# A change to a kernel

A Trainium2 kernel in Tile. Each change is traced through the code before it is run; then its result is given, and at the end why.

## The inputs

From the reference program:

~~~python
D_MODEL = 1024
BATCH = 1
SEQ = 1024
DEPTH = 1
DEC_BATCH = 8
DEC_SEQ = 4
PAST_LEN = 8192
PAGE_SIZE = 128
HEAD_DIM = 64
N_HEADS = D_MODEL // 128
N_KV_HEADS = 2
Q_GROUP = N_HEADS // N_KV_HEADS
WINDOW = 128
ATTN_WIDTH = N_HEADS * HEAD_DIM
KV_WIDTH = N_KV_HEADS * HEAD_DIM
SSM_WIDTH = D_MODEL // 2
GROUP_CH = 16
SSM_GROUPS = SSM_WIDTH // GROUP_CH
SSM_STATE = 64
D_FF = 4 * D_MODEL
IN_COLS = ATTN_WIDTH + 2 * KV_WIDTH + SSM_WIDTH + 2 * D_MODEL
EPS = 1e-6
DT_MIN = 0.001
DT_MAX = 0.1
NEG_INF = -1e30
kernel_name = "gated_s5_swa_sink_hybrid_step"
_drawn_inputs = setup_inputs
def setup_inputs(seed: int = 0) -> dict:
    key = jax.random.key(seed)
    ks = jax.random.split(key, 32)
    f32 = jnp.float32
    nrm = lambda k, shape, s: jax.random.normal(k, shape, f32) * s
    rows = min(WINDOW, PAST_LEN)
    L, G, P, GC = DEPTH, SSM_GROUPS, SSM_STATE, GROUP_CH
    n_idx = jnp.arange(P, dtype=f32)
    return {
        'x_prompt': nrm(ks[0], (BATCH, SEQ, D_MODEL), 1.0),
        'x_sample': nrm(ks[1], (DEC_BATCH, DEC_SEQ, D_MODEL), 1.0),
        'cache_k': nrm(ks[2], (L, DEC_BATCH, rows, N_KV_HEADS, HEAD_DIM), 1.0),
        'cache_v': nrm(ks[3], (L, DEC_BATCH, rows, N_KV_HEADS, HEAD_DIM), 1.0),
        'state_ssm_re': nrm(ks[4], (L, DEC_BATCH, G, P), 0.5),
        'state_ssm_im': nrm(ks[5], (L, DEC_BATCH, G, P), 0.5),
        'norm1_g': 1.0 + nrm(ks[6], (L, D_MODEL), 0.02),
        'w_in': nrm(ks[7], (L, D_MODEL, IN_COLS), D_MODEL ** -0.5),
        'b_gate': nrm(ks[8], (L, 2 * D_MODEL), 0.01),
        'q_norm_g': 1.0 + nrm(ks[9], (L, HEAD_DIM), 0.02),
        'k_norm_g': 1.0 + nrm(ks[10], (L, HEAD_DIM), 0.02),
        'attn_sinks': nrm(ks[11], (L, N_HEADS), 0.5),
        'lam_re': -0.5 + nrm(ks[12], (L, G, P), 0.01),
        'lam_im': math.pi * n_idx + nrm(ks[13], (L, G, P), 0.01),
        'log_step': jax.random.uniform(ks[14], (L, G), f32, math.log(DT_MIN), math.log(DT_MAX)),
        'b_re': nrm(ks[15], (L, G, P, GC), (2 * GC) ** -0.5),
        'b_im': nrm(ks[16], (L, G, P, GC), (2 * GC) ** -0.5),
        'c_re': nrm(ks[17], (L, G, GC, P), P ** -0.5),
        'c_im': nrm(ks[18], (L, G, GC, P), P ** -0.5),
        'd_skip': nrm(ks[19], (L, SSM_WIDTH), 1.0),
        'w_glu': nrm(ks[20], (L, SSM_WIDTH, SSM_WIDTH), SSM_WIDTH ** -0.5),
        'b_glu': nrm(ks[21], (L, SSM_WIDTH), 0.01),
        'w_attn_o': nrm(ks[22], (L, ATTN_WIDTH, D_MODEL), ATTN_WIDTH ** -0.5),
        'w_ssm_o': nrm(ks[23], (L, SSM_WIDTH, D_MODEL), SSM_WIDTH ** -0.5),
        'w_out': nrm(ks[24], (L, D_MODEL, D_MODEL), D_MODEL ** -0.5),
        'norm2_g': 1.0 + nrm(ks[25], (L, D_MODEL), 0.02),
        'w_up': nrm(ks[26], (L, D_MODEL, D_FF), D_MODEL ** -0.5),
        'w_down': nrm(ks[27], (L, D_FF, D_MODEL), D_FF ** -0.5),
    }
def setup_inputs(seed=0):
    import zlib
    import numpy as np
    out = dict(_drawn_inputs(seed))
    spreads = {}
    factors = {'b_gate': 27.57,
     'q_norm_g': 8.0,
     'attn_sinks': 26.107,
     'lam_re': 16.419,
     'b_glu': 58.028,
     'norm2_g': 3.163}
    for name, (base, spread) in spreads.items():
        noise = np.random.default_rng([zlib.crc32(name.encode()), seed]).standard_normal(out[name].shape)
        drawn = base * np.exp(spread * noise) if base else spread * noise
        out[name] = __import__('jax').numpy.asarray(drawn.astype(out[name].dtype))
    for name, factor in factors.items():
        out[name] = (out[name] * factor).astype(out[name].dtype)
    return out
~~~

## The kernel

This version passes the check below. Parts that the changes do not touch are left out, as marked.

~~~python
import math
from contextlib import ExitStack
import numpy as np
import concourse.bacc as bacc
import concourse.bass as bass
import concourse.tile as tile
from concourse import bass_utils, mybir
from concourse._compat import with_exitstack
F32 = mybir.dt.float32
F32R = mybir.dt.float32r
I32 = mybir.dt.int32
AF = mybir.ActivationFunctionType
# ... lines 13 to 15 left out
D = 1024
SEQ = 1024
NB = 8
NS = 4
T = SEQ + NB * NS
CH = T // 3
# ... lines 22 to 24 left out
NH = 8
NG = 32
P = 128
# ... lines 28 to 30 left out
TH = T // 2
# ... lines 32 to 50 left out
def trunk_kernel(ctx, tc, xt, wts, wff, pp_d, cp_d, g1_d, abias, sbias, ckt, cvr, ck_tail, cv_tail,
                 yt, kp, vp, hpr, kc_o, vc_o, kn_o, vn_o, hsr, hsi):
    nc = tc.nc
    mm_ = nc.tensor.matmul
    V = nc.vector
    A = nc.scalar
    G = nc.gpsimd
    chunks = [slice(c * CH, (c + 1) * CH) for c in range(3)]
    cpool = ctx.enter_context(tc.tile_pool(name="cpool", bufs=1))
    apool = ctx.enter_context(tc.tile_pool(name="apool", bufs=1))
    tpool = ctx.enter_context(tc.tile_pool(name="tpool", bufs=3))
    wpool = ctx.enter_context(tc.tile_pool(name="wpool", bufs=2))
    dpool = ctx.enter_context(tc.tile_pool(name="dpool", bufs=1, space=DRAM))
    def newT(name):
        return tpool.tile([P, T], F32, tag="T", name=name)
    def newT2(name, dt=F32):
        return tpool.tile([P, T], dt, tag="T2", name=name)
    g1 = cpool.tile([P, 8], F32, name="g1")
    nc.sync.dma_start(g1, g1_d)
    last = [None]
    def pin(d, after=True):
        if after and last[0]:
            tc.add_manual_dep(
                d.ins, last[0],
                mybir.DependencyInfo(mybir.DependencyClass.NoSync, mybir.DependencyReason.DATA),
                reason="load order",
            )
        last[0] = d.ins.name
    def follow(x, *names):
        for n in names:
            tc.add_manual_dep(
                x.ins, n,
                mybir.DependencyInfo(mybir.DependencyClass.NoSync, mybir.DependencyReason.DATA),
                reason="issue order",
            )
        return x.ins.name
    def in_turn(xs, *names):
        for x in xs:
            names = (follow(x, *names),)
# ... lines 90 to 94 left out
    def load_part(w, a, b, chain=True):
        (u, raw), whi, wlo = w
        s = slice(a, b)
        pin(nc.sync.dma_start(raw[:, s], wts[u, :, s]), chain)
        A.copy(whi[:, s], raw[:, s])
        V.tensor_sub(wlo[:, s], raw[:, s], whi[:, s].bitcast(F32))
    def load_unit(u, ahead=3000):
        w = open_unit(u)
        with tc.high_priority(offset=ahead):
            load_part(w, 0, 1024, not ahead)
# ... lines 105 to 107 left out
    def mm3(out, b, a, s, first, last):
        (wh, wl), (ah, al) = b, a
        mm_(out, wh, ah[:, s], start=first, stop=False)
        mm_(out, wh, al[:, s], start=False, stop=False)
        mm_(out, wl, ah[:, s], start=False, stop=last)
    def gemm_k(blocks, acts, ps):
        n = len(blocks)
        for i in range(n):
            for c in range(3):
                mm3(ps[c][:, :CH], blocks[i], acts[i], chunks[c], i == 0, i == n - 1)
    def gemm_c(blocks, acts, ps, c):
        n = len(blocks)
        for i in range(n):
            mm3(ps[:, :CH], blocks[i], acts[i], chunks[c], i == 0, i == n - 1)
    def rsqrt(pool, a, shape, tag):
        yi = pool.tile(shape, I32, tag="rs_i", name=f"{tag}_i")
        y = pool.tile(shape, F32, tag="rs_y", name=f"{tag}_y")
        t = pool.tile(shape, F32, tag="rs_t", name=f"{tag}_t")
        V.tensor_scalar(yi, a.bitcast(I32), 1, None, ALU.logical_shift_right)
        V.tensor_scalar(yi, yi, -1.0, 1597463007.0, ALU.mult, ALU.add)
        for it in range(3):
            src = yi.bitcast(F32) if it == 0 else y
            V.tensor_mul(t, src, src)
# ... lines 131 to 141 stand in the diff
        V.tensor_scalar(a[:32, 8:9], ss[:32, 8:9], EPS, None, ALU.add)
        y = rsqrt(pool, a, [P, 9], name)
        yh = pool.tile([P, 9], F32R, tag="rs_yh", name=f"{name}_yh")
        yl = pool.tile([P, 9], F32, tag="rs_yl", name=f"{name}_yl")
        V.tensor_copy(yh, y)
        V.tensor_sub(yl, y, yh.bitcast(F32))
        for d, v in zip(diag, (yh.bitcast(F32), yl)):
            V.tensor_mul(
                d[:, 0:SEQ].rearrange("p (b t) -> p b t", t=P),
                ident.unsqueeze(1).to_broadcast([P, 8, P]), v[:, 0:8].unsqueeze(2).to_broadcast([P, 8, P]),
            )
            V.tensor_scalar(d[:, SEQ:], ident[:, 0:32], v[:, 8:9], None, ALU.mult)
        for c in range(3):
            pb = new_ps(f"{name}_pb")
            for i, d in enumerate(diag):
                mm_(pb[:, :CH], ones1, d[:, chunks[c]], start=(i == 0), stop=(i == 1))
            A.copy(r[:, chunks[c]], pb[:, :CH])
# ... lines 159 to 164 left out
    x2_d = dpool.tile([8, P, T], F32, name="x2_d")
    h_d = dpool.tile([7, P, 16, TH], F32, name="h_d")
    t4_d = dpool.tile([4, P, TH], F32, name="t4_d")
    psx = ctx.enter_context(ExitStack())
    pp1 = psx.enter_context(tc.tile_pool(name="ps", bufs=3, space=PSUM))
    with ExitStack() as ph1:
        def mmt(name):
            return pp1.tile([P, 512], F32, tag="mm", name=name)
        def msa(name):
            return pp1.tile([P, 512], F32, tag="sa", bufs=2, name=name)
        def msb(name):
            return pp1.tile([P, 512], F32, tag="sb", bufs=2, name=name)
        def msc(name):
            return pp1.tile([P, 512], F32, tag="sc", bufs=1, name=name)
        phs = ExitStack()
        sp = phs.enter_context(tc.tile_pool(name="ssm", bufs=1))
# ... lines 181 to 183 left out
        for k in range(8):
            xr = newT(f"xr{k}") if k % 2 == 0 else newT2(f"xr{k}")
            g = g1[:, k : k + 1]
            for s in chunks if k == 0 else (slice(0, T),):
                pin(nc.sync.dma_start(xr[:, s], xt[k, :, s]))
                A.activation(hi8[:, k, s], xr[:, s], AF.Copy, scale=g)
                V.scalar_tensor_tensor(lo8[:, k, s], xr[:, s], g, hi8[:, k, s].bitcast(F32),
                                       ALU.mult, ALU.subtract)
# ... lines 192 to 196 left out
            xrs.append(xr)
        w2 = (
            (U_IN + 2, sp.tile([P, 1152], F32, tag="ut", bufs=2, name="wraw2")[:, :1024]),
            sp.tile([P, 1024], F32R, tag="wint", bufs=2, name="whi2"),
            sp.tile([P, 1024], F32R, tag="wint", bufs=2, name="wlo2"),
        )
        load_part(w2, 0, 1024)
        w01 = [w[1:] for w in w01] + [w2[1:], load_unit(U_IN + 3, ahead=0)]
        def sum_squares(acc, acc2):
            for k, xr in enumerate(xrs):
# ... lines 207 to 210 left out
                else:
                    A.activation(xr if k else acc, xr, AF.Square)
                    if k:
                        V.tensor_add(acc, acc, xr)
            V.tensor_add(acc, acc, acc2)
        cp = cpool.tile([P, CPW], F32, name="cp")
        pin(nc.sync.dma_start(cp, cp_d))
        def C(n, a=0, b=None):
            lo, hi = CP[n]
            return cp[:, lo + a : (hi if b is None else lo + b)]
        ident = C("ident")
        ones1 = cpool.tile([P, P], F32R, name="ones1")
        V.tensor_scalar(ones1, ident, 0.0, 1.0, ALU.mult, ALU.add)
        def evac_r(ps, dst, c):
            with tc.high_priority(offset=3000):
                V.tensor_mul(dst[:, chunks[c]], ps[:, :CH], r1[:, chunks[c]])
        def z_tile(m, dst):
            w = load_unit(U_IN + m)
            for c in range(3):
                ps = mmt(f"z{m}_{c}")
                gemm_c([blk(w, k) for k in range(8)], xacts, ps, c)
                evac_r(ps, dst, c)
        bh = cpool.tile([P, 20], F32, name="bh")
        def gate_tile(m):
            gs = newT2(f"gs{m}")
            z_tile(10 + m, gs)
            A.activation(gs, gs, AF.Tanh, bias=bh[:, m : m + 1], scale=0.5)
            nc.sync.dma_start(g_d[m], gs)
        with phs:
# ... lines 240 to 248 left out
            acc = sp.tile([P, 1152], F32, tag="wt2", name="ssq1")[:, :T]
            acc2 = sp.tile([P, 8, 136], F32, tag="yb", name="ssq1b").rearrange("p a b -> p (a b)")[:, :T]
            diag1 = [newT2(f"diag1{i}", F32R) for i in range(2)]
            sum_squares(acc, acc2)
            def by_time(ap, c=None):
                if c is None:
                    return ap[:, 0:SEQ].rearrange("p (j i) -> p j i", i=8)
                nt = CH if c < 2 else SEQ - 2 * CH
                return ap[:, c * CH : c * CH + nt].rearrange("p (j i) -> p j i", i=8)
            def u_tile(q, ps, scaled):
                un = (newT2 if scaled else newT)(f"un{q}")
                unv = un[:, 0:SEQ].rearrange("p (i j) -> p j i", i=8)
                with tc.high_priority(offset=3000):
                    for c in range(3):
                        nt = CH if c < 2 else SEQ - 2 * CH
                        j0 = c * CH // 8
                        o = unv[:, j0 : j0 + nt // 8, :]
                        pv = ps[c][:, :nt].rearrange("p (j i) -> p j i", i=8)
                        if scaled:
                            V.tensor_mul(o, pv, by_time(r1, c))
                        else:
                            A.copy(o, pv)
                    if scaled:
                        V.tensor_mul(un[:, SEQ:], ps[2][:, SEQ - 2 * CH : CH], r1[:, SEQ:])
                    else:
                        A.copy(un[:, SEQ:], ps[2][:, SEQ - 2 * CH : CH])
                return un
            u0 = [mmt(f"u0_{c}") for c in range(3)]
            u1 = [msa("u1_0"), msa("u1_1"), msc("u1_2")]
            for k in range(8):
                for ps, w in ((u0, w01[0]), (u1, w01[1])):
                    for c in range(3):
# ... lines 281 to 287 stand in the diff
            step = small([P, W])
            A.activation(step, Q("lst"), AF.Exp)
            lrs = small([P, W])
            V.tensor_mul(lrs, Q("lamr"), step)
            mag = small([P, W])
            A.activation(mag, lrs, AF.Exp)
            m8 = small([P, W])
            A.activation(m8, lrs, AF.Exp, scale=8.0)
            th = small([P, 2, W])
            V.tensor_mul(th[:, 0, :], Q("lami"), step)
            MAGIC = 12582912.0
            c1 = 6.28125
            c2 = float(np.float32(np.float64(2 * math.pi - 6.28125) // 2.0**-20 * 2.0**-20))
            c3 = float(np.float32(2 * math.pi - 6.28125 - c2))
            tn = small([P, W])
            def reduce2pi(a, n):
                V.tensor_scalar(n, a, 1.0 / (2 * math.pi), MAGIC, ALU.mult, ALU.add)
                V.tensor_scalar(n, n, -MAGIC, None, ALU.add)
                for cc in (c1, c2, c3):
                    V.scalar_tensor_tensor(a, n, -cc, a, ALU.mult, ALU.add)
            reduce2pi(th[:, 0, :], tn)
            V.tensor_scalar(th[:, 1, :], th[:, 0, :], 8.0, None, ALU.mult)
# ... lines 310 to 312 left out
            V.tensor_scalar(hx, thf, 0.5, None, ALU.mult)
# ... lines 314 to 318 left out
            V.tensor_scalar(sn, z, 1.0 / f(13), None, ALU.mult)
            V.tensor_scalar(cs, z, -1.0 / f(14), None, ALU.mult)
            for kk in (11, 9, 7, 5, 3):
                V.scalar_tensor_tensor(sn, sn, (-1.0) ** ((kk - 1) // 2) / f(kk), z, ALU.add, ALU.mult)
            for kk in (12, 10, 8, 6, 4, 2):
                V.scalar_tensor_tensor(cs, cs, (-1.0) ** (kk // 2) / f(kk), z, ALU.add, ALU.mult)
            V.scalar_tensor_tensor(sn, sn, 1.0, hx, ALU.add, ALU.mult)
            V.tensor_scalar(cs, cs, 1.0, None, ALU.add)
            sin2 = hx.rearrange("p (a g) -> p a g", a=2)
            cos2 = z.rearrange("p (a g) -> p a g", a=2)
            V.scalar_tensor_tensor(hx, sn, 2.0, cs, ALU.mult, ALU.mult)
            V.scalar_tensor_tensor(z, sn, -2.0, sn, ALU.mult, ALU.mult)
            V.tensor_scalar(z, z, 1.0, None, ALU.add)
# ... lines 332 to 351 left out
            def powers(E, t12, xr_, xi_, w, steps):
                for base, n in steps:
                    o = slice(base + 1, base + 1 + n)
# ... lines 355 to 363 left out
            G.tensor_scalar(Q("c2"), Q("c2"), -1.0, None, ALU.mult)
# ... lines 365 to 446 left out
            def stage1(q):
# ... lines 448 to 464 left out
                for h in range(2):
                    pt = msb(f"wtp{q}{h}")
# ... lines 467 to 516 left out
            def stage2(q, ut, s1o):
# ... lines 518 to 523 left out
                for hb in range(2):
                    pv = [msa(f"pv{q}{hb}{ri}") for ri in range(2)]
# ... lines 526 to 591 left out
            def u_full(q):
                ps = []
# ... lines 594 to 623 left out
        ap_ = qp.enter_context(tc.tile_pool(name="attn", bufs=1))
        q4 = ap_.tile([P, 4, T], F32, name="q4")
        kt = ap_.tile([P, T], F32, name="kt")
# ... lines 627 to 662 left out
        for c in range(3):
            pt = msb(f"rqp{c}")
# ... lines 665 to 674 left out
        for t_ in (4, 0, 1, 2, 3):
            z = kt if t_ == 4 else q4[:, t_, :]
            for c in range(3):
# ... lines 678 to 681 left out
                V.scalar_tensor_tensor(z[:, s], z[:, s], C("kg") if t_ == 4 else qg8, pb[:, :CH],
                                       ALU.mult, ALU.mult)
        nc.sync.dma_start(kp, kt[:, SEQ - WIN : SEQ])
        nc.sync.dma_start(vp, vt[:, SEQ - WIN : SEQ])
        nc.sync.dma_start(kn_o, kt[:, SEQ:])
        nc.sync.dma_start(vn_o, vt[:, SEQ:])
        vtok = ap_.tile([P, 8, P], F32, name="vtok")
        vnew = ap_.tile([32, P], F32, name="vnew")
        for c in range(3):
            pt = msb(f"vtp{c}")
            for b in range(4 * c, min(4 * c + 4, 9)):
                n = P if b < 8 else T - 1024
                nc.tensor.transpose(pt[:n, (b - 4 * c) * P : (b - 4 * c + 1) * P],
                                    vt[:, b * P : b * P + n], ident)
            if c < 2:
                A.copy(vtok[:, 4 * c : 4 * c + 4, :], pt.rearrange("p (b d) -> p b d", d=P))
            else:
                A.copy(vnew, pt[:32, :P])
        def sink_terms(mx, sk, n, name):
            nm = ap_.tile([P, n], F32, tag=f"nm{n}", bufs=2, name=f"nm{name}")
            V.tensor_scalar(nm, mx, -1.0, None, ALU.mult)
            es = ap_.tile([P, n], F32, tag=f"es{n}", bufs=2, name=f"es{name}")
            V.tensor_add(es, sk, nm)
            A.activation(es, es, AF.Exp)
            return nm, es
        sa_read = []
        def attn_scores(b):
# ... lines 709 to 711 left out
            st = ap_.tile([P, NH, 256], F32, tag="st", bufs=2, name=f"st{b}")
            mx = ap_.tile([P, NH], F32, tag="mx", bufs=2, name=f"mx{b}")
            ss = ap_.tile([P, NH], F32, tag="ss", bufs=2, name=f"ss{b}")
            for mp in range(2):
                mms = []
                pst = [msa(f"sc{b}{mp}{h}") for h in range(2)]
                for m2 in range(2):
                    m = 2 * mp + m2
                    for h in (1, 0):
                        hs_ = slice(64 * h, 64 * h + 64)
                        mms.append(mm_(pst[h][:, m2 * 256 : m2 * 256 + nk], q4[hs_, m, b * P : b * P + P],
                                       kt[hs_, k0 : k0 + nk], start=True, stop=True))
                in_turn(mms, *sa_read)
                for m2 in range(2):
                    for h in range(2):
                        hd = 4 * h + 2 * mp + m2
                        rd = V.tensor_tensor_reduce(
                            st[:, hd, :nk], pst[h][:, m2 * 256 : m2 * 256 + nk], ab[:, hd, bo : bo + nk],
                            1.0, C("sink", hd, hd + 1), ALU.add, ALU.max, mx[:, hd : hd + 1],
                        )
                sa_read[:] = [rd.ins.name]
            nm, es = sink_terms(mx, C("sink"), NH, f"{b}")
            for hd in range(NH):
                A.activation(st[:, hd, :nk], st[:, hd, :nk], AF.Exp, bias=nm[:, hd : hd + 1],
                             accum_out=ss[:, hd : hd + 1])
            return nk, st, ss, es
        def attn_out(b, nk, st, ss, es):
            V.tensor_add(ss, ss, es)
            V.reciprocal(ss, ss)
            for hd in range(NH):
                V.tensor_scalar(st[:, hd, :nk], st[:, hd, :nk], ss[:, hd : hd + 1], None, ALU.mult)
            pts = []
            for kb in range(nk // P):
                for h in range(2):
                    pt = msb(f"pt{b}{h}{kb}")
                    for m in range(4):
                        nc.tensor.transpose(pt[:, m * P : (m + 1) * P],
                                            st[:, 4 * h + m, kb * P : (kb + 1) * P], ident)
                    ptt = ap_.tile([P, 512], F32, tag="ptt", bufs=4, name=f"ptt{b}{h}{kb}")
                    cp_ = A.copy(ptt, pt)
                    pts.append((h, kb, ptt))
            po = msc(f"po{b}")
            mms = []
            nkb = nk // P
            for h, kb, ptt in reversed(pts):
                vb = (b - 1 + kb) if b else 0
                mms.append(mm_(po[64 * h : 64 * h + 64, :], vtok[:, vb, 64 * h : 64 * h + 64], ptt,
# ... lines 759 to 829 stand in the diff
        alo = apool.tile([P, 8, T], F32R, tag="Alo", name="a_lo")
        sacts = [(ahi[:, q, :], alo[:, q, :]) for q in range(4)]
        aacts = [(ahi[:, 4 + q, :], alo[:, 4 + q, :]) for q in range(4)]
        def split(hi, lo, src):
            A.copy(hi, src)
            V.tensor_sub(lo, src, hi.bitcast(F32))
        def nat(ap):
            return ap[:, 0:SEQ].rearrange("p (j i) -> p j i", i=8)
        def perm(ap):
            return ap[:, 0:SEQ].rearrange("p (i j) -> p j i", i=8)
        for q in range(4):
            gr = newT2(f"gr{q}")
# ... lines 842 to 844 left out
            split(h_[:, SEQ:], l_[:, SEQ:], gr[:, SEQ:])
        wg = None
        for m in range(4):
            if m % 2 == 0:
                wg = load_unit(U_GLU + m // 2)
            gr = newT2(f"gr2{m}")
            nc.sync.dma_start(gr, y_d[m])
            th = newT2(f"gth{m}")
            for c in range(3):
                ps = mmt(f"glu{m}_{c}")
                gemm_c([blk(wg, (m % 2) * 4 + k) for k in range(4)], aacts, ps, c)
                A.activation(th[:, chunks[c]], ps[:, :CH], AF.Tanh, bias=bh[:, 16 + m : 17 + m], scale=0.25)
            V.scalar_tensor_tensor(nat(th), nat(th), 1.0, perm(gr), ALU.add, ALU.mult)
            V.scalar_tensor_tensor(th[:, SEQ:], th[:, SEQ:], 1.0, gr[:, SEQ:], ALU.add, ALU.mult)
            split(*sacts[m], th)
        for m in range(4):
            split(ahi[:, 4 + m, :SEQ], alo[:, 4 + m, :SEQ], q4[:, m, :SEQ])
        split(ahi[:, 4:, SEQ:], alo[:, 4:, SEQ:], q4[:, :, SEQ:])
        qp.close()
    with ExitStack() as ph2:
        accp = ph2.enter_context(tc.tile_pool(name="accp", bufs=1))
        _mi = [0]
        def mmt2(name):
            i = _mi[0]
            _mi[0] += 1
            tag, n = (("mm", 3), ("sa", 2), ("mm", 3), ("sb", 2), ("mm", 3), ("sa", 2), ("sb", 2))[i % 7]
            return pp1.tile([P, 512], F32, tag=tag, bufs=n, name=name)
        def mst2(name):
            return pp1.tile([P, 512], F32, tag="sc", bufs=1, name=name)
        fwp = ph2.enter_context(tc.tile_pool(name="fwp", bufs=1))
        _wn = [0]
        raws = {}
        def prep_sums(u, pool, ahead=4000):
            with tc.high_priority(offset=ahead):
                def raw(i, held):
                    n = f"f{u}_{i}"
                    if held and pool is not None:
                        return pool.tile([P, 512], F32, tag="wh", bufs=4, name=n)
                    return fwp.tile([P, 512], F32, tag="wr", bufs=7, name=n)
# ... lines 884 to 892 left out
        def split_w(u, i, tags, ahead=4000):
            with tc.high_priority(offset=ahead):
# ... lines 895 to 897 left out
                w = (accp if tag[0] == "a" else wpool).tile([P, 2, 512], F32R, tag=tag, name=f"fw{u}_{i}")
                A.copy(w[:, 0], x)
                V.tensor_sub(w[:, 1], x, w[:, 0].bitcast(F32))
            return w
        with ExitStack() as phs:
            mxp = phs.enter_context(tc.tile_pool(name="mix", bufs=1))
            mhi = mxp.tile([P, 8, T], F32R, name="m_hi")
            mlo = mxp.tile([P, 8, T], F32R, name="m_lo")
            def ssm_o(m, w, early=False):
                ts_ = newT2(f"ts{m}")
                nc.sync.dma_start(ts_, g_d[8 + m])
                for c in range(3):
                    ps = pp1.tile([P, 512], F32, tag="mm", name=f"so{m}_{c}") if early else mmt2(f"so{m}_{c}")
# ... lines 911 to 914 left out
            def attn_o(m, w, ts_):
                ta = newT(f"ta{m}")
                nc.sync.dma_start(ta, g_d[m])
                for c in range(3):
                    s = chunks[c]
                    ps = mmt2(f"ao{m}_{c}")
# ... lines 921 to 950 left out
            sacc = newT2("ssq2")
            g2n = cpool.tile([P, 8], F32, name="g2n")
            V.tensor_scalar(g2n, C("g2"), -1.0, None, ALU.mult)
            SA = {0: 0, 6: 1, 3: 2, 1: 3}
            def fill(hi, lo, src, scale=None):
                if scale is None:
                    A.copy(hi, src)
                    V.tensor_sub(lo, src, hi.bitcast(F32))
                else:
                    A.activation(hi, src, AF.Copy, scale=scale)
                    V.scalar_tensor_tensor(lo, src, scale, hi.bitcast(F32), ALU.mult, ALU.subtract)
            def fill_a(r, j, src, scale=None):
                fill(sa_hi[:, SA[r], j], sa_lo[:, SA[r], j], src, scale)
            xbs = []
            for i, m in enumerate((0, 4, 1, 5, 2, 6, 3, 7)):
                j = m % 4
                w = load_unit(U_OUT + m)
                if m < 4:
                    x2 = xa = newT(f"x2_{m}")
                    q1 = newT(f"q1_{j}")
                else:
                    x2 = xb = accp.tile([P, T], F32, tag=f"a{j}", name=f"x2_{m}")
                    xbs.append(xb)
                nc.sync.dma_start(x2, xt[m])
                sq = newT2(f"sq2{m}") if i else sacc
# ... lines 976 to 978 left out
                for c in range(3):
                    s = chunks[c]
                    if i:
                        gemm_c([blk(w, k) for k in range(8)], macts, pss[c], c)
                    V.tensor_add(x2[:, s], x2[:, s], pss[c][:, :CH])
                    A.activation(sq[:, s], x2[:, s], AF.Square)
                    if i:
                        G.tensor_add(sacc[:, s], sacc[:, s], sq[:, s])
                nc.sync.dma_start(x2_d[m], x2)
                ga, gb, gan = C("g2", j, j + 1), C("g2", 4 + j, 5 + j), g2n[:, j : j + 1]
                t1, b22 = q1[:, :TH], q1[:, TH:]
                if m < 4:
                    fill_a(0, j, xa[:, :TH], ga)
                    G.tensor_add(t1, xa[:, :TH], xa[:, TH:])
                    fill_a(6, j, t1, ga)
                else:
                    q2 = newT2(f"q2_{j}")
                    t2, t3 = q2[:, :TH], q2[:, TH:]
                    with tc.high_priority(offset=40):
                        A.activation(b22, xb[:, TH:], AF.Copy, scale=gb)
                        V.scalar_tensor_tensor(t2, t1, gan, b22, ALU.mult, ALU.add)
                        fill_a(3, j, t2)
                    V.scalar_tensor_tensor(t3, xa[:, TH:], gan, b22, ALU.mult, ALU.add)
                    fill_a(1, j, t3)
                    V.scalar_tensor_tensor(t2, xb[:, :TH], gb, t2, ALU.mult, ALU.add)
# ... lines 1004 to 1007 left out
        with ExitStack() as phs:
            fp_ = phs.enter_context(tc.tile_pool(name="fpool", bufs=1))
            pp2 = phs.enter_context(tc.tile_pool(name="ps2", bufs=1, space=PSUM))
            sb_ = fp_.tile([P, 3, 2, 4, TH], F32R, name="slot_b")
            slots = [(sa_hi[:, SA[r]], sa_lo[:, SA[r]]) if r in SA else None for r in range(7)]
            for i, r in enumerate((2, 4, 5)):
                slots[r] = (sb_[:, i, 0], sb_[:, i, 1])
            def psd(tag, name):
                return pp2.tile([P, 2, 512], F32, tag=tag, name=name)
            def tmp(name):
                return fp_.tile([P, 2, TH], F32, tag="tm", bufs=3, name=name)
            def product(ps, w, r, start):
                ah, al = slots[r]
                for j in range(4):
                    wh, wl = [w[:, i, j * P : (j + 1) * P] for i in range(2)]
                    for c in range(2):
                        s = slice(c * TQ, (c + 1) * TQ)
                        o = ps[:, c, :TQ]
                        k = dict(skip_group_check=not start)
                        mm_(o, wh, ah[:, j, s], start=start and j == 0, stop=False, **k)
                        mm_(o, wh, al[:, j, s], start=False, stop=False, **k)
                        mm_(o, wl, ah[:, j, s], start=False, stop=j == 3, **k)
            def pv(ps):
                return ps[:, :, :TQ]
            def hv(ap):
                return ap.rearrange("p (c t) -> p c t", c=2)
            def quads(ta, tb):
# ... lines 1035 to 1046 stand in the diff
                    if item:
# ... lines 1048 to 1066 stand in the diff
                def ev(r, x):
                    if r == 0:
                        out(A.copy, c11, x)
                    elif r == 3:
                        out(A.copy, c21, x)
                    elif r == 6:
                        out(A.copy, c22, x)
                        out(A.copy, c12, x)
                    elif r == 1:
                        out(V.tensor_sub, c22, c22, x)
                    elif r == 2:
                        out(V.tensor_add, c11, c11, x)
                    elif r == 4:
# ... lines 1080 to 1082 left out
                def end():
                    for h in (h0, h1):
                        V.scalar_tensor_tensor(h, h, 0.0, r2, ALU.max, ALU.mult)
                        A.activation(h, h, AF.Square)
                    qc, qd = tmp(f"hc{p}"), tmp(f"hd{p}")
                    t1, t3, t2, t4 = qc[:, 0], qc[:, 1], qd[:, 0], qd[:, 1]
                    b11, b12, b21, b22 = h0[:, :TH], h0[:, TH:], h1[:, :TH], h1[:, TH:]
                    G.tensor_add(t1, b11, b12)
                    G.tensor_sub(t3, b22, b12)
                    G.tensor_sub(t2, b22, t1)
                    G.tensor_add(t4, t2, b21)
                    for r, x in enumerate((b11, t3, b21, t2, t4, b22, t1)):
                        nc.sync.dma_start(h_d[r, :, p, :], x)
# ... lines 1096 to 1120 stand in the diff
                    for r in rs:
                        hi, lo = slots[r]
                        for j in (0, 2):
                            s = slice(j, j + 2)
                            i = _sn[0] % 5
                            _sn[0] += 1
                            st = tmp(f"st{g}_{r}{j}") if i < 3 else newT2(f"st{g}_{r}{j}").rearrange(
                                "p (a t) -> p a t", a=2)
                            nc.sync.dma_start(st, h_d[r, :, 4 * g + j : 4 * g + j + 2, :])
                            A.copy(hi[:, s], st)
                            V.tensor_sub(lo[:, s], st, hi[:, s].bitcast(F32))
# ... lines 1132 to 1143 stand in the diff
                    out(V.tensor_tensor, c, c, x, op)
                    if final and g == 3:
                        s = slice(h * TH, (h + 1) * TH)
                        nc.sync.dma_start(yt[2 * mp + m, :, s], (y0, y1)[m][:, s])
                def ev(r, x):
                    if r == 0:
                        acc(c11, x, ALU.add, final=False)
                    elif r == 3:
                        acc(c21, x, ALU.subtract, final=False)
                    elif r == 6:
                        acc(c22, x, ALU.add, final=False)
                        acc(c12, x, ALU.subtract, final=False)
                    elif r == 1:
                        acc(c22, x, ALU.subtract, 1, 1)
                    elif r == 2:
                        acc(c11, x, ALU.add, 0, 0)
                    elif r == 4:
                        acc(c21, x, ALU.add, 1, 0)
                    else:
                        acc(c12, x, ALU.add, 0, 1)
                return dict(u=F_DN + n, ev=ev)
            for n in range(17):
                cur = None
                if n < 16:
                    cur = down_item(n)
                    if n % 4 == 0:
                        load_slots(n // 4, (0, 3, 6))
                    prep_sums(F_DN + n, fp_)
# ... lines 1172 to 1177 stand in the diff
    b = xs.reshape(NB, NS, D).transpose(1, 0, 2).reshape(NB * NS, D)
    return np.ascontiguousarray(np.concatenate([a, b], 0).T).reshape(8, P, T)
def _tiles(w, kt):
    k, n = w.shape
    return w.reshape(kt, P, n // P, P).transpose(2, 1, 0, 3)
def _head_order():
    idx = []
    for m in range(4):
        for h in (m, m + 4):
            idx.extend(range(h * HD, h * HD + HD))
    return np.array(idx)
def _pack_weights(w_in, w_glu, w_attn_o, w_ssm_o, w_out, w_up, w_down):
    ho = _head_order()
# ... lines 1191 to 1194 left out
    parts.append(_tiles(w_glu, 4).reshape(2, 2, P, 512).transpose(0, 2, 1, 3).reshape(2, P, 1024))
    wo = np.stack([_tiles(w, 4).reshape(4, 2, P, 512).transpose(0, 2, 1, 3) for w in (w_ssm_o, w_attn_o[ho])], 1)
    parts.append(wo.reshape(8, P, 1024))
    parts.append(_tiles(w_out, 8).reshape(8, P, 1024))
# ... lines 1199 to 1231 left out
def _pack_consts(g2, qg, kg, b_gate, b_glu, sinks):
# ... lines 1233 to 1236 left out
    put("ident", np.eye(P, dtype=np.float32))
    put("onesd", np.full((P, 1), 1.0 / D, np.float32))
# ... lines 1239 to 1247 left out
    put("g2", g2.reshape(8, P).T)
# ... lines 1249 to 1255 left out
def _bias_tables():
# ... lines 1257 to 1265 left out
    kb = np.concatenate([np.repeat(np.arange(NB), P), np.tile(np.arange(NB), NS)])[None, :]
# ... lines 1267 to 1269 left out
    sb = np.stack([
# ... lines 1271 to 1273 left out
def kernel(**inputs):
    a = {k: np.asarray(v) for k, v in inputs.items()}
    L = {k: v[0] for k, v in a.items() if not k.startswith("x_")}
    ab, sb = _bias_tables()
# ... lines 1278 to 1311 left out
    yt, kp, vp, hp, kc, vc, kn, vn, hsr, hsi = [np.asarray(r[f"out_{i}_dram"]) for i in range(len(out_shapes))]
# ... lines 1313 to 1327 left out
~~~

## The check

Each version is built for the chip and then run in the instruction-level simulator with its race detector on. The run must end, and the outputs must be finite and agree with the reference within bounds. A version can fail by a data race, a semaphore race, a deadlock, NaN or inf, wrong values, a read of memory that it has not written, or a refusal by the build. The simulator fills memory that was never written with NaN and refuses most reads of bytes that still belong to an earlier tile. Tile gives a tile its slot at its first write; tiles of one tag take their slots in the order in which the code first writes them, while other ready work may be reordered; a deadlock over slots is found when the kernel is built.

## Change 1, to the kernel above

~~~diff
--- before.py
+++ after.py
@@ -131,11 +131,13 @@
             V.scalar_tensor_tensor(t, t, -0.5, a, ALU.mult, ALU.mult)
             V.scalar_tensor_tensor(y, t, 1.5, src, ALU.add, ALU.mult)
         return y
-    def token_rsqrt_bcast(pool, new_ps, acc, diag, r, name):
+    def token_sums(new_ps, acc, name):
         ss = new_ps(f"{name}_ss")
         for b in range(9):
             n = P if b < 8 else T - 1024
             mm_(ss[:n, b : b + 1], acc[:, b * P : b * P + n], C("onesd"), start=True, stop=True)
+        return ss
+    def token_rsqrt_bcast(pool, new_ps, ss, diag, r, name):
         a = pool.tile([P, 9], F32, tag="rs_a", name=f"{name}_a")
         V.memset(a, 1.0)
         V.tensor_scalar(a[:, 0:8], ss[:, 0:8], EPS, None, ALU.add)
@@ -281,7 +283,7 @@
                         mm3(ps[c][:, :CH], blk(w, k), xacts[k], chunks[c], k == 0, k == 7)
             un01 = [u_tile(0, u0, False), u_tile(1, u1, False)]
             r1 = newT("r1")
-            token_rsqrt_bcast(cpool, msb, acc, diag1, r1, "n1")
+            token_rsqrt_bcast(cpool, msb, token_sums(msb, acc, "n1"), diag1, r1, "n1")
             V.tensor_scalar(bh, cp[:, CP["bg"][0] : CP["bl"][1]], 0.5, None, ALU.mult)
             W = 48
             sgn = Q("sgn")
@@ -759,71 +761,74 @@
                                start=(kb == nkb - 1), stop=(kb == 0)))
             in_turn(mms, cp_.ins.name)
             V.tensor_copy(q4[:, :, b * P : b * P + P], po.rearrange("p (m t) -> p m t", t=P))
+        def attn_sample():
+            kall = newT("kall")
+            nc.sync.dma_start(kall[:, :1024], ckt)
+            V.tensor_copy(kall[:, 1024:], kt[:, SEQ:])
+            vc = ap_.tile([P, NB, P], F32, name="vc")
+            nc.sync.dma_start(vc, cvr)
+            qs = ap_.tile([P, 4, 32], F32, name="qs")
+            V.tensor_copy(qs, q4[:, :, SEQ:])
+            halves = (slice(0, 64), slice(64, 128))
+            sbs = [ap_.tile([P, T], F32, tag="sb", bufs=2, name=f"sb{h}") for h in range(2)]
+            ssts = [newT(f"sst{h}") for h in range(2)]
+            mxs = [ap_.tile([P, 3], F32, tag="smx", bufs=2, name=f"smx{h}") for h in range(2)]
+            ptbs = [ap_.tile([P, 9, P], F32, tag="ptb", bufs=2, name=f"ptb{h}") for h in range(2)]
+            for h in range(2):
+                nc.sync.dma_start(sbs[h], sbias[h])
+            for c in range(3):
+                s = chunks[c]
+                pst = [msa(f"ssc{h}{c}") for h in range(2)]
+                mms = []
+                for h in (1, 0):
+                    hs_ = halves[h]
+                    mms.append(mm_(pst[h][:, :CH], qs[hs_, :, :].rearrange("p m t -> p (m t)"), kall[hs_, s],
+                                   start=True, stop=True))
+                in_turn(mms, *sa_read)
+                for h in range(2):
+                    mx = mxs[h]
+                    rd = V.tensor_tensor_reduce(
+                        ssts[h][:, s], pst[h][:, :CH], sbs[h][:, s], 1.0,
+                        C("ssink", h, h + 1) if c == 0 else mx[:, c - 1 : c], ALU.add, ALU.max, mx[:, c : c + 1],
+                    )
+                sa_read[:] = [rd.ins.name]
+            for h in range(2):
+                sst, mx, ptb = ssts[h], mxs[h], ptbs[h]
+                nm, es = sink_terms(mx[:, 2:3], C("ssink", h, h + 1), 1, f"s{h}")
+                ss = ap_.tile([P, 1], F32, tag="sss", bufs=2, name=f"sss{h}")
+                A.activation(sst, sst, AF.Exp, bias=nm, accum_out=ss)
+                V.tensor_add(ss, ss, es)
+                V.reciprocal(ss, ss)
+                V.tensor_scalar(sst, sst, ss, None, ALU.mult)
+                for c in range(3):
+                    pt = msb(f"spt{h}{c}")
+                    for kb in range(4 * c, min(4 * c + 4, 9)):
+                        n = P if kb < 8 else 32
+                        nc.tensor.transpose(pt[:n, (kb - 4 * c) * P : (kb - 4 * c + 1) * P],
+                                            sst[:, kb * P : kb * P + n], ident)
+                    if c < 2:
+                        A.copy(ptb[:, 4 * c : 4 * c + 4, :], pt.rearrange("p (b t) -> p b t", t=P))
+                    else:
+                        A.copy(ptb[:32, 8, :], pt[:32, :P])
+            po = msc("pos")
+            mms = []
+            for kb in range(9):
+                for h in range(2):
+                    hs_ = halves[h]
+                    if kb < 8:
+                        mms.append(mm_(po[hs_, :P], vc[:, kb, hs_], ptbs[h][:, kb, :],
+                                       start=(kb == 0), stop=False))
+                    else:
+                        mms.append(mm_(po[hs_, :P], vnew[:, hs_], ptbs[h][:32, kb, :], start=False, stop=True))
+            in_turn(mms)
+            V.tensor_copy(q4[:, :, SEQ:], po[:, :P].rearrange("p (m t) -> p m t", t=32))
         prev = attn_scores(0)
         for b in range(8):
             nxt = attn_scores(b + 1) if b < 7 else None
             attn_out(b, *prev)
+            if b == 3:
+                attn_sample()
             prev = nxt
-        kall = newT("kall")
-        nc.sync.dma_start(kall[:, :1024], ckt)
-        V.tensor_copy(kall[:, 1024:], kt[:, SEQ:])
-        vc = ap_.tile([P, NB, P], F32, name="vc")
-        nc.sync.dma_start(vc, cvr)
-        qs = ap_.tile([P, 4, 32], F32, name="qs")
-        V.tensor_copy(qs, q4[:, :, SEQ:])
-        halves = (slice(0, 64), slice(64, 128))
-        sbs = [ap_.tile([P, T], F32, tag="sb", bufs=2, name=f"sb{h}") for h in range(2)]
-        ssts = [newT(f"sst{h}") for h in range(2)]
-        mxs = [ap_.tile([P, 3], F32, tag="smx", bufs=2, name=f"smx{h}") for h in range(2)]
-        ptbs = [ap_.tile([P, 9, P], F32, tag="ptb", bufs=2, name=f"ptb{h}") for h in range(2)]
-        for h in range(2):
-            nc.sync.dma_start(sbs[h], sbias[h])
-        for c in range(3):
-            s = chunks[c]
-            pst = [msa(f"ssc{h}{c}") for h in range(2)]
-            mms = []
-            for h in (1, 0):
-                hs_ = halves[h]
-                mms.append(mm_(pst[h][:, :CH], qs[hs_, :, :].rearrange("p m t -> p (m t)"), kall[hs_, s],
-                               start=True, stop=True))
-            in_turn(mms, *sa_read)
-            for h in range(2):
-                mx = mxs[h]
-                rd = V.tensor_tensor_reduce(
-                    ssts[h][:, s], pst[h][:, :CH], sbs[h][:, s], 1.0,
-                    C("ssink", h, h + 1) if c == 0 else mx[:, c - 1 : c], ALU.add, ALU.max, mx[:, c : c + 1],
-                )
-            sa_read[:] = [rd.ins.name]
-        for h in range(2):
-            sst, mx, ptb = ssts[h], mxs[h], ptbs[h]
-            nm, es = sink_terms(mx[:, 2:3], C("ssink", h, h + 1), 1, f"s{h}")
-            ss = ap_.tile([P, 1], F32, tag="sss", bufs=2, name=f"sss{h}")
-            A.activation(sst, sst, AF.Exp, bias=nm, accum_out=ss)
-            V.tensor_add(ss, ss, es)
-            V.reciprocal(ss, ss)
-            V.tensor_scalar(sst, sst, ss, None, ALU.mult)
-            for c in range(3):
-                pt = msb(f"spt{h}{c}")
-                for kb in range(4 * c, min(4 * c + 4, 9)):
-                    n = P if kb < 8 else 32
-                    nc.tensor.transpose(pt[:n, (kb - 4 * c) * P : (kb - 4 * c + 1) * P],
-                                        sst[:, kb * P : kb * P + n], ident)
-                if c < 2:
-                    A.copy(ptb[:, 4 * c : 4 * c + 4, :], pt.rearrange("p (b t) -> p b t", t=P))
-                else:
-                    A.copy(ptb[:32, 8, :], pt[:32, :P])
-        po = msc("pos")
-        mms = []
-        for kb in range(9):
-            for h in range(2):
-                hs_ = halves[h]
-                if kb < 8:
-                    mms.append(mm_(po[hs_, :P], vc[:, kb, hs_], ptbs[h][:, kb, :],
-                                   start=(kb == 0), stop=False))
-                else:
-                    mms.append(mm_(po[hs_, :P], vnew[:, hs_], ptbs[h][:32, kb, :], start=False, stop=True))
-        in_turn(mms)
-        V.tensor_copy(q4[:, :, SEQ:], po[:, :P].rearrange("p (m t) -> p m t", t=32))
         for m in range(NGATE0, 16):
             gate_tile(m)
         ahi = apool.tile([P, 8, T], F32R, tag="Ahi", name="a_hi")
@@ -1035,12 +1040,13 @@
                 return [hv(t[:, h * TH : (h + 1) * TH]) for t in (ta, tb) for h in range(2)]
             W6 = ("whi", "wlo", "wraw")
             W10 = ("whi", "wlo", "wraw", "a0", "a1", "whi", "wlo", "wraw", "a2", "a3")
-            order = ((0, 0), (1, 1), (1, 2), (0, 3), (1, 4), (1, 5), (0, 6))
+            steady = ((0, 0), (1, 1), (1, 2), (0, 3), (1, 4), (1, 5), (0, 6))
             banks = {0: "X", 1: "C", 2: "Y", 3: "X", 4: "C", 5: "D", 6: "X"}
             def out(f, *a):
                 with tc.high_priority(offset=8000):
                     f(*a)
-            def step(n, first, second, tags, ahead=4000):
+            cps = {}
+            def step(n, first, second, tags, ahead=4000, order=steady, between={}):
                 ws = {}
                 for side, r in order:
                     item = (first, second)[side]
@@ -1048,19 +1054,19 @@
                         ws[r] = split_w(item["u"], r, tags, ahead)
                 xy = ("A", "B") if n % 2 == 0 else ("B", "A")
                 tag = {"X": xy[0], "Y": xy[1], "C": "C", "D": "D"}
-                ps = {}
+                ps = cps
                 for side, r in order:
                     item = (first, second)[side]
                     if not item:
                         continue
+                    if r in between:
+                        between[r]()
                     k = banks[r]
                     start = r not in (3, 4, 6)
                     if start:
                         ps[k] = psd(tag[k], f"{k}{n}")
                     product(ps[k], ws[r], r, start)
                     item["ev"](r, pv(ps[k]))
-                if second and second.get("end"):
-                    second["end"]()
             def up_item(p):
                 h0, h1 = newT(f"h{p}_0"), newT2(f"h{p}_1")
                 c11, c12, c21, c22 = quads(h0, h1)
@@ -1096,25 +1102,45 @@
                 return dict(u=F_UP + p, ev=ev, end=end)
             for j in range(4):
                 fill(slots[2][0][:, j], slots[2][1][:, j], xbs[j][:, :TH], C("g2", 4 + j, 5 + j))
+            for j in range(4):
+                fill(slots[5][0][:, j], slots[5][1][:, j], xbs[j][:, TH:], C("g2", 4 + j, 5 + j))
             t4s = [tmp(f"t4_{i}") for i in range(2)]
             for j in range(4):
                 t4 = t4s[j // 2][:, j % 2]
                 nc.sync.dma_start(t4, t4_d[j])
                 fill(slots[4][0][:, j], slots[4][1][:, j], t4)
-            for j in range(4):
-                fill(slots[5][0][:, j], slots[5][1][:, j], xbs[j][:, TH:], C("g2", 4 + j, 5 + j))
+            accs = {}
+            def load_acc(m):
+                a = accp.tile([P, T], F32, tag=f"a{m}", name=f"y{m}") if m < 4 else (
+                    newT if m < 7 else newT2)(f"y{m}")
+                nc.sync.dma_start(a, x2_d[m])
+                accs[m] = a
+            nss = []
+            def ps_d(n):
+                return psd("D", n)[:, 0, :]
+            def sums2():
+                nss.append(token_sums(ps_d, sacc, "n2"))
+            def norm2():
+                dg = [tmp(f"diag2{i}").rearrange("p a t -> p (a t)").bitcast(F32R) for i in range(2)]
+                token_rsqrt_bcast(cpool, ps_d, nss[0], dg, r2, "n2")
             prev = None
             for p in range(16):
                 cur = up_item(p)
                 if p:
                     prep_sums(F_UP + p, fp_)
-                step(p, cur, prev, W6 if p in (0, 15) else W10, 4000 if p else 1000)
                 if p == 0:
+                    step(p, cur, cur, W6, 1000, ((0, 0), (0, 3), (1, 1), (0, 6)), {3: sums2})
                     r2 = newT2("r2")
-                    dg = [tmp(f"diag2{i}").rearrange("p a t -> p (a t)").bitcast(F32R) for i in range(2)]
-                    token_rsqrt_bcast(cpool, lambda n: psd("D", n)[:, 0, :], sacc, dg, r2, "n2")
+                elif p == 1:
+                    step(p, cur, prev, W10, 4000, steady[:1] + steady[2:], {4: norm2})
+                else:
+                    step(p, cur, prev, W10 if p < 13 else W6)
+                if p:
+                    prev["end"]()
+                if p >= 13:
+                    load_acc(p - 13)
                 prev = cur
-            accs = {}
+            load_acc(3)
             _sn = [0]
             def load_slots(g, rs):
                 with tc.high_priority(offset=1500):
@@ -1132,12 +1158,9 @@
             def down_item(n):
                 g, mp = n // 4, n % 4
                 if g == 0:
-                    for i in range(2):
-                        m = 2 * mp + i
-                        a = accp.tile([P, T], F32, tag=f"a{m}", name=f"y{m}") if m < 4 else (
-                            newT if m < 7 else newT2)(f"y{m}")
-                        nc.sync.dma_start(a, x2_d[m])
-                        accs[m] = a
+                    for m in (2 * mp, 2 * mp + 1):
+                        if m not in accs:
+                            load_acc(m)
                 y0, y1 = accs[2 * mp], accs[2 * mp + 1]
                 c11, c12, c21, c22 = quads(y0, y1)
                 def acc(c, x, op, m=0, h=0, final=True):
@@ -1172,6 +1195,8 @@
                 if n % 4 == 1:
                     load_slots(n // 4, (1, 2, 4, 5))
                 step(16 + n, cur, prev, W6)
+                if n == 0:
+                    prev["end"]()
                 prev = cur
 def _token_major_to_feature(xp, xs):
     a = xp.reshape(SEQ, D)
~~~

### Trace

1. The hunks, in the diff's order.
 - `token_rsqrt_bcast` is divided: `token_sums` makes the `_ss` PSUM tile, and the rest takes `ss`.
 - The n1 call passes `token_sums(msb, acc, "n1")`; tag `sb`.
 - The sample attention becomes `attn_sample()`, called after `attn_out(3)`. It touches tags T, `sb`, `ptb`, `smx`, PSUM `sa`, `sb`, `sc`, and `q4[:, :, SEQ:]`.
 - `step` gets `order` and `between`, a PSUM dictionary `cps` that lasts over steps, and no longer calls `end`.
 - Fills of slot 5 go before those of slot 4.
 - `load_acc`, `sums2` and `norm2` are new: tags `a0`..`a3`, PSUM D, tag `tm`, T2.
 - The up loop gives step 0 the order r = 0, 3, 1, 6 and step 1 the order without r = 1. `W10` ends at p = 12. Accumulators 0 to 3 load early.
 - `down_item` loads only missing accumulators; `end` is called after steps 1 to 16.

2. n1. `ss` is written by nine `mm_` calls on `[:n, b:b+1]`, then read by `V.tensor_scalar(a[:, 0:8], ss[:, 0:8], ...)`. The argument is evaluated before the call body, so the write order of tag `sb` is still `n1_ss`, then three `n1_pb`. `V.memset(a, 1.0)` merely follows the matmuls in the text. Nothing else differs.

3. `attn_sample` at b = 3. Does it meet an unready operand? At that point `nxt = attn_scores(4)` and `attn_out(3)` have been traced. `kt` and `vnew` were complete before the loop. `qs` reads `q4[:, :, SEQ:]`, columns 1024 to 1055; `attn_out(b)` writes only `b*P : b*P+P`, at most 1023. The sample columns are written back once, from `po[:, :P]`, and are next read by `split(ahi[:, 4:, SEQ:], ...)`. So values agree.

4. Slots in `attn_sample`. T receives `kall`, `sst0`, `sst1` in the same order as before, and the printed attention loop allocates no other T tile. `st4` keeps one of two `st` slots; `st5` takes the other after `attn_out(3)`. `sc`, one buffer: `po3` is copied out before `pos`, and `pos` is copied before `po4`. For `sa`, the sample matmuls follow `sa_read`, which is the last read of scores(4), and scores(5) follows the sample's last read. `msb` tiles are all copied out by `A.copy` in order. No cycle shows. The halves of `pos` are partitions 0-63 and 64-127, so their start flags act on different quadrants: the Trainium skill (PSUM page) gives the zero region as bank times the quadrants written.

5. The persistent PSUM dictionary. Step 0, n = 0: X has tag A, Y tag B. r = 0 starts X0 (A); r = 3 accumulates in X0; r = 1 starts C0; r = 6 accumulates in X0. Step 1: X has tag B, Y tag A. r = 0 starts X1 (B), r = 2 starts Y1 (A) after X0's last reader, r = 3 goes on in X1, and r = 4 needs `ps["C"]`. Is there a C? `ps = cps` still holds C0, and step 1 has no r = 1 to replace it. r = 4 with `start=False` adds onto r = 1's product of item 0. That is the intended sum. Step 2 starts C2 at r = 1, after r = 4's reader. Closed.

6. Bank D. First writes: `n2_ss` (step 0, before r = 3), three `n2_pb` (step 1, before r = 4), then D1 at r = 5. `n2_ss` is read by the two `tensor_scalar` calls before the first `n2_pb`. This is acyclic. `norm2` uses `r2` as a closure variable; `r2 = newT2("r2")` is bound after step 0, before step 1. `sacc` is complete before this phase and read by `sums2`.

7. T2 slots, three. `h0_1` is first written in step 0, `h1_1` at step 1's r = 3, then `r2` in `norm2`. `sacc` was released after `sums2`, so three live tiles fit. `h2_1` takes `h0_1`'s slot after `end` of item 0, called after step 1. `tm`, three: the two `t4` tiles are done before the diagonals need them, and `hc0`/`hd0` follow the diagonals' last matmul. Closed.

8. Order of `ev` per item. In the steady order, step p runs r = 0, 3, 6 for the current item, and step p + 1 runs 1, 2, 4, 5 for it. So an item sees 0, 3, 6, 1, 2, 4, 5. Does step 0 keep 6 before 1? The call is `step(p, cur, cur, W6, 1000, ((0, 0), (0, 3), (1, 1), (0, 6)), {3: sums2})`. With both sides `cur`, the sequence is:
 - r = 0: `out(A.copy, c11, x)`, writes `h0_0[:, :528]`;
 - r = 3: `out(A.copy, c21, x)`, writes `h0_1[:, :528]`, so tile `h0_1` gets its slot;
 - r = 1: `out(V.tensor_sub, c22, c22, x)`, reads `h0_1[:, 528:1056]`;
 - r = 6: `out(A.copy, c22, x)`, then `out(A.copy, c12, x)`.

9. Who writes `c22` before that read? `quads(h0, h1)` yields `c11, c12` from `h0` and `c21, c22` from `h1`, as slices `h * TH : (h + 1) * TH`, TH = 528. `up_item` only allocates with `newT`/`newT2`. The evs of r = 0 and 3 touch `c11` and `c21`. `item["ev"](r, pv(ps[k]))` is called directly after each product, with nothing deferred. `out` raises priority only; Tile orders accesses by the traced sequence, so the later `A.copy` to `c22` waits for the earlier `tensor_sub` and cannot be hoisted. The right half of `h0_1` is therefore read while it holds bytes of an earlier T2 tile (the slots served `sq2`, `q2` and `sacc` before). The simulator refuses that read.

10. Were the refusal absent, r = 6 would overwrite `c22` with what X0 then holds, and r = 1's term would be lost from one quadrant of the item. That would be wrong values, but it comes later.

11. Remaining places. In step 1 the omitted r = 1 is never redone for item 0. For accumulators: step 12 is the last with `a` tags, and `load_acc(0)` to `load_acc(2)` come after steps 13 to 15, `load_acc(3)` after the loop, so each DMA waits for step 12's matmuls at most. `down_item(0)` and `(1)` find 0 to 3 in `accs`; 4 to 6 take T slots freed after `end` of item 15, called after step 16. All sixteen `end` calls occur once. The tag choice in `split_w` and the body of `prep_sums` are left out; no verdict rests on them.

12. Weighing. The moved attention, the shared C bank and the D order close. The step 0 order does not: `V.tensor_sub` reads `c22` of `h0_1` before its first writer, on every schedule. Wrong values would follow only if that read were allowed. The forecast is a refused read of bytes still belonging to an earlier tile.

Verdict before the run: it reads memory that it has not written, or goes out of bounds (chance of passing: 3 in 100).

### Result

The version read memory that it had not written, or went out of bounds.

~~~text
RuntimeError: Attempt to read data for sbuf tensor h0_1_6259 (id: 474) accessed memory that's potentially conflicting with
  - sq27_6123 (line 67, id: 468)
~~~

## Trying a fix

Steps 8 and 9 found it: `h0_1` in the message is item 0's T2 tile, whose `c22` half r = 1 reads unwritten; the older `sq27` still owns those bytes. The repair puts r = 6, the only copy into `c22`, before r = 1 in step 0.

~~~diff
--- before.py
+++ after.py
@@ -1130,5 +1130,5 @@
                     prep_sums(F_UP + p, fp_)
                 if p == 0:
-                    step(p, cur, cur, W6, 1000, ((0, 0), (0, 3), (1, 1), (0, 6)), {3: sums2})
+                    step(p, cur, cur, W6, 1000, ((0, 0), (0, 3), (0, 6), (1, 1)), {3: sums2})
                     r2 = newT2("r2")
                 elif p == 1:
~~~

Item 0 now sees 0, 3, 6, 1, then 2, 4, 5, the steady order, so `c22` is copied before the subtraction. X0 takes its three products in a row, and C0 still lasts for r = 4 of step 1. No tile or bank is added. The risk is a fault after the old stop, in the D tiles, the early accumulators, or the left-out weight code, where the splits now run 0, 3, 6, 1. The counts close, so a pass is likely. Chance of passing: 88 in 100.

The patched version passed the check.

The run confirms the reordered step 0, and the three risks of the forecast did not show in the simulator; the patched version was not run on a chip. The patch cures the fault. It gives up r = 1's product between r = 3 and r = 6, so r = 6 now directly follows r = 3 in X0. Moving r = 1 back to step 1 would also mend it, but would drop more of the change.

## Why change 1 failed

The deciding rules are from the code, where r = 6 initialises `c22` and r = 1 only updates it, and from the check's rule on an earlier tile's bytes.

Before the change, step 0 had `prev` as None, so only r = 0, 3 and 6 ran there, and item 0's r = 1 came in step 1.

By the code a chip would be harmed too: r = 6's copy would overwrite r = 1's term (not run).

The trace in hindsight. The forecast was right, by the right cause; steps 8 and 9 decided it.

One side claim is false. Step 11 says accumulators "4 to 6 take T slots freed after `end` of item 15". T has three slots, last held by `h13_0`, `h14_0` and `h15_0`. Their `end` calls come after steps 14, 15 and 16, so only the third of these slots waits for item 15.

Step 10's loss of a term follows from the code but was not run; the patched version does not have it. That version's pass also settles, for the simulator, the moved attention, the kept C0 and the D order of steps 3 to 7.

To carry over. When a change reorders products whose evacuations include both first writes and read-modify-write updates, list for each output quadrant which index initialises it and check that this index still comes before that quadrant's updates in every special-case order.
